# A change to a kernel

A Trainium2 kernel in raw Bass. Each change is traced through the code before it is run; then its result is given, and at the end why.

## The inputs

From the reference program:

~~~python
D_MODEL = 1024
BATCH = 1
SEQ = 512
DEPTH = 1
N_MIXERS = 2
D_FF = 4 * D_MODEL
EPS = 1e-6
GLA_HEADS = 4
GLA_DK = D_MODEL // 2
GLA_DV = D_MODEL
GLA_HEAD_K = GLA_DK // GLA_HEADS
GLA_HEAD_V = GLA_DV // GLA_HEADS
GLA_GATE_RANK = 16
GLA_GATE_NORM = 16.0
GLA_CHUNK = 64
GLA_IN = 2 * GLA_DK + 2 * GLA_DV + GLA_GATE_RANK
FOX_HEADS = 16
FOX_HEAD_DIM = D_MODEL // FOX_HEADS
FOX_BLOCK = 128
FOX_IN = 3 * D_MODEL + FOX_HEADS + D_MODEL
GDN_HEAD_K = 128
GDN_HEAD_V = 128
GDN_HEADS = D_MODEL // GDN_HEAD_V
GDN_CONV = 4
GDN_CHUNK = 64
GDN_QK_DIM = GDN_HEADS * GDN_HEAD_K
GDN_V_DIM = GDN_HEADS * GDN_HEAD_V
GDN_CONV_DIM = 2 * GDN_QK_DIM + GDN_V_DIM
ATT_HEAD_DIM = 128
ATT_HEADS = D_MODEL // ATT_HEAD_DIM
ATT_KV_HEADS = 2
ATT_Q_DIM = ATT_HEADS * ATT_HEAD_DIM
ATT_KV_DIM = ATT_KV_HEADS * ATT_HEAD_DIM
IDX_HEADS = 8
IDX_DIM = 64
TOPK_MAX = 256
Q_BLOCK = 128
ROPE_THETA = 500000.0
ROPE_FRACTION = 4
D_FF_2 = 4 * D_MODEL
_drawn_inputs = setup_inputs
def setup_inputs(seed=0):
    out = dict(first_inputs(seed))
    for name, value in second_inputs(seed + 1).items():
        if name != "x":
            out[name + "_2"] = value
    return out
def setup_inputs(seed=0):
    import zlib
    import numpy as np
    out = dict(_drawn_inputs(seed))
    spreads = {}
    factors = {'norm_mix_g_2': 3.689,
     'gdn_norm_g_2': 7.784,
     'q_norm_g_2': 8.0,
     'k_norm_g_2': 8.0,
     'norm_mlp_g_2': 11.252}
    for name, (base, spread) in spreads.items():
        noise = np.random.default_rng([zlib.crc32(name.encode()), seed]).standard_normal(out[name].shape)
        drawn = base * np.exp(spread * noise) if base else spread * noise
        out[name] = __import__('jax').numpy.asarray(drawn.astype(out[name].dtype))
    for name, factor in factors.items():
        out[name] = (out[name] * factor).astype(out[name].dtype)
    return out
~~~

## The kernel

This version passes the check below. Parts that the changes do not touch are left out, as marked.

~~~python
from contextlib import ExitStack
import numpy as np
import concourse.bass as bass
from concourse import mybir
F32 = mybir.dt.float32
F32R = mybir.dt.float32r
U32 = mybir.dt.uint32
ALU = mybir.AluOpType
ACT = mybir.ActivationFunctionType
AX = mybir.AxisListType
P = 128
SEQ, D, DFF = 512, 1024, 4096
KT = D // P
TT = SEQ // P
# ... lines 15 to 75 left out
def build(nc, t, out, const_square, const_wide, upto=99):
    with ExitStack() as ctx:
# ... lines 78 to 118 left out
        def tiles(ap, n=TT):
            return ap.rearrange("p (t c) -> p t c", t=n)
# ... lines 121 to 150 left out
        def dve_split(dve, q):
            dve.wait_ge(s["w_hi_ready"], q.n + 1)
            dve.tensor_tensor(w_lo[q.par][:], raw[q.par][:], w_hi[q.par][:].bitcast(F32),
                              ALU.subtract).then_inc(s["w_ready"], 1)
# ... lines 155 to 343 left out
        def dve_gates(dve):
            q = Panel(N_GK, 0, 0, 0)
            dve_split(dve, q.next())
# ... lines 347 to 353 left out
            dve_split(dve, Panel(N_GLA, 12, 0, 1))
# ... lines 355 to 449 left out
        def act_gla(act):
# ... lines 451 to 484 left out
            def body(hp2, e, front):
                h = 2 * hp2 + e
                yb = head_in[e][:, 2:4]
                def q(u):
                    return Panel(N_GLA, 12, hp2, 6 * (e + 1) + u)
# ... lines 490 to 492 left out
                for xh in range(2):
                    act.wait_ge(s["vt_ps"], 2 * h + xh + 1)
                    act.copy(v_tok[:, :, xh * P:(xh + 1) * P], tiles(b[4 + xh][:])).then_inc(s["vt_sb"], 1)
# ... lines 496 to 508 left out
                act.copy(kd_tok, tiles(b[2][:])).then_inc(s["kdt_sb"], 1)
# ... lines 510 to 529 left out
        def dve_gla(dve):
# ... lines 531 to 548 left out
            for u in range(6):
                q = Panel(N_GLA, 12, 0, u)
                if u:
                    dve_split(dve, q.next())
# ... lines 553 to 557 left out
            def body(hp2, e, front):
                h = 2 * hp2 + e
                gate, yb = head_in[e][:, 4:6], head_in[e][:, 2:4]
                def q(u):
                    return Panel(N_GLA, 12, hp2, 6 * (e + 1) + u)
                exponent(h, 2)
                dve.wait_ge(s["slev"], NL * h + 1)
                dve.tensor_tensor(a_t, tiles(b[0][:]), mask(0), ALU.mult).then_inc(s["at_r"], 1)
                if front:
                    dve_split(dve, q(1))
                for lv in range(LEVELS):
# ... lines 569 to 573 left out
                    dve.tensor_tensor(tiles(sm[:, lv % 2]), tiles(b[(lv + 1) % 2][:]), mask(lv + 1),
                                      ALU.mult).then_inc(s["sm_r"], 1)
                    if front and lv % 2 == 0:
                        dve_split(dve, q(2 + lv // 2))
                if front:
                    evac(h + 1, e + 1, 2, q(2))
                    dve_split(dve, q(5))
# ... lines 581 to 592 left out
                if front:
                    evac(h + 1, e + 1, 4, q(4))
                    dve_split(dve, q(6))
# ... lines 596 to 617 left out
        def pool_gla(pool):
            with pool.Fori(0, GLA_H // 2) as hp2:
                for e in range(2):
                    h = 2 * hp2 + e
                    qf, kf = head_in[e][:, 0], head_in[e][:, 1]
                    def add(lv):
                        pool.wait_ge(s["sm_r"], LEVELS * h + lv + 1)
                        pool.wait_ge(s["at_r"], NL * h + lv + 1)
                        pool.tensor_tensor(a_t, a_t, tiles(sm[:, lv % 2]), ALU.add).then_inc(s["at_r"], 1)
# ... lines 627 to 670 left out
        def dve_wout(dve, base, i, gain):
            for k in range(KT):
                q = Panel(base, 0, 0, k)
                dve_split(dve, q.next())
# ... lines 675 to 727 left out
        def dve_mlp(dve, base, i):
            n = KT * GROUPS * i
            def group(g, last):
                for u in range(16):
                    q = Panel(base, 16, g, u)
                    if not (last and i == 1 and u == 15):
                        dve_split(dve, q.next())
# ... lines 735 to 817 left out
        def act_out(act, k):
            act.wait_ge(s["y_ps"], k + 1)
            act.copy(y_tok[:, :, k * P:(k + 1) * P], tiles(b[2 + k % 2][:])).then_inc(s["y_sb"], 1)
# ... lines 821 to 968 left out
        def act_in1(act):
            dst = [small, ik] + [iqs[:, j] for j in range(4)] + [ak[:, 0], ak[:, 1], av[:, 0], av[:, 1]]
            for u in range(10):
# ... lines 972 to 977 left out
                if u == 1:
                    act.wait_ge(s["wt_ps"], 1)
                    act.mul(w_tok, tiles(b[0][:])[:, :, 64:64 + IDX_H], (IDX_H * IDX_D) ** -0.5).then_inc(s["wt_sb"], 1)
# ... lines 981 to 994 left out
            for i in range(2):
                act.wait_ge(s["av_ps"], i + 1)
                act.copy(v_key[i], tiles(b[2 + i][:])).then_inc(s["av_sb"], 1)
# ... lines 998 to 1019 left out
        def dve_in1(dve):
            dve.memset(gb[0:64, :], 0.0).then_inc(s["z_b"], 1)
            for u in range(10):
                dve_split(dve, Panel(N_IN1, 0, 0, u).next())
# ... lines 1024 to 1223 left out
        dec = take(TT, P)
        ek = take(SEQ)
        a_tr = take(TT, P)
# ... lines 1227 to 1230 left out
        vb_tok, kbe_tok = tiles(rr[:, 0]), tiles(rr[:, 1])
# ... lines 1232 to 1242 left out
        sems("c_chain oo_c ub0 c_in c_y c_s tz_t tz_d pick_r bc_ps bc_sb eg_r l_sq l_ss l_ln l_r l_y kb_r vb_r "
             "dm_a dm_b dm_c dec_r ek_a ek_b ek_c kk_ps kk_r qk_ps qk_r kbe_r qd_r tok_ps tok_sb al_r yy_ps y_sb2 "
# ... lines 1245 to 1264 left out
        def pe_gdn(pe):
# ... lines 1266 to 1272 left out
            def body(hp2, e, front):
# ... lines 1274 to 1288 left out
                for bk, rhs, done in ((b[4], kb, s["kk_ps"]), (b[5], qn, s["qk_ps"])):
# ... lines 1290 to 1300 left out
                for lv in range(LEVELS):
# ... lines 1302 to 1315 left out
                    if lv == 0:
                        pe.wait_ge(s["kk_r"], h + 1)
# ... lines 1318 to 1334 left out
                    if lv == 1:
                        pe.wait_ge(s["qk_r"], h + 1)
# ... lines 1337 to 1377 left out
                pe.wait_ge(s["qk_r"], h + 1)
                if front:
                    pe.wait_ge(s["l_ln"], 2 * h + 3)
                for tt in range(TT):
                    last = pe.matmul(b[3][:, tt * P:(tt + 1) * P], v_new[:, tt, :], dec[:, tt, :],
# ... lines 1383 to 1409 left out
        def act_gdn(act):
# ... lines 1411 to 1430 left out
            def body(hp2, e, front):
# ... lines 1432 to 1434 left out
                def q(u):
                    return Panel(N_GDN, 10, hp2, 5 * (e + 1) + u)
                def tanh(u, src):
                    act_tanh(act, 10 * hp2 + 5 * (e + 1) + u, (e + 1 + u) % 2, src)
                def tok(i):
                    act.wait_ge(s["tok_ps"], 3 * h + i + 1)
                    act.copy((vb_tok, kbe_tok, kdec_tok)[i], tiles(b[(4, 5, 4)[i]][:])).then_inc(s["tok_sb"], 1)
# ... lines 1442 to 1468 left out
                for f in range(2):
                    act.copy(u_m[:, 2 * f:2 * f + 2], tiles(b[2 * f + 1][:])[:, 2 * f:2 * f + 2]).then_inc(s["u_sb"], 1)
# ... lines 1471 to 1491 left out
                if front:
                    act.wait_ge(s["ek_a"], g + 1)
                    act.activation(ek, ek, ACT.Exp, scale=-1.0).then_inc(s["ek_b"], 1)
                act.wait_ge(s["oo_ss"], h + 1)
                act.activation(r_o, b[0][:], ACT.Ln, scale=1.0 / P, bias=eps[:]).then_inc(s["oo_ln"], 1)
                act.wait_ge(s["oo_ln"], h + 2)
                act.activation(r_o, r_o, ACT.Exp, scale=-0.5).then_inc(s["oo_r"], 1)
                if front:
                    wait_panel(act, q(4))
                    tanh(4, g_bank[q(4).par][:])
                act.wait_ge(s["oo_y4"], h + 1)
                act.mul(m_hi[:, bass.ds(h, 1)].rearrange("p a t -> p (a t)"), y_o, 0.5).then_inc(s["oo_hi"], 1)
            gdn_heads(act, body)
        def act_decays(act, g):
            act.wait_ge(s["dm_b"], g + 1)
            act.activation(dec, dec, ACT.Exp).then_inc(s["dm_c"], 1)
            act.activation(eg_b, gc_b, ACT.Exp).then_inc(s["eg_r"], 1)
        def dve_gdn(dve):
            dve.memset(ub[:, 0:CONV - 1], 0.0).then_inc(s["memsets"], 1)
            dve.sem_inc(s["ub0"], 1)
            dve.sem_inc(s["gdn_done"], 1)
            dve.wait_ge(s["memsets"], 4)
            def head(hp2, e):
                g = 2 * hp2 + e
                o = 3 * (e % 2)
                def picks():
                    for i in range(2):
                        dve.tensor_copy(pick[0:40, i], ident[0:40, bass.ds(32 * i + g, 1)].broadcast_to([40, P])
                                        ).then_inc(s["pick_r"], 1)
                def conv(u, steps):
                    y = qkv[:, o + u]
                    for jj in steps:
                        w = conv_w[:, bass.ds(jj * 24 + u * 8 + g, 1)]
                        if jj == 0:
                            dve.wait_ge(s["c_in"], 3 * g + u + 1)
                            dve.tensor_scalar(y, ub[:, 0:SEQ], w, None, ALU.mult).then_inc(s["c_chain"], 1)
                        else:
                            dve.wait_ge(s["c_chain"], 9 * g + 3 * u + jj)
                            dve.scalar_tensor_tensor(y, ub[:, jj:jj + SEQ], w, y, ALU.mult, ALU.add
                                                     ).then_inc(s["c_chain"] if jj < CONV - 1 else s["c_y"], 1)
                        if jj == CONV - 1:
                            dve.wait_ge(s["c_y"], 3 * g + u + 1)
                            dve.sem_inc(s["ub0"], 1)
                def tanh_in(u):
                    i = 10 * hp2 + 5 * e + u
                    dve.wait_ge(s["tz_t"], i + 1)
                    return tz[:, (5 * e + u) % 2], i
                def silu(u):
                    y = qkv[:, o + u]
                    th, i = tanh_in(u)
                    dve.scalar_tensor_tensor(y, th, 1.0, y, ALU.add, ALU.mult).then_inc(s["c_s"], 1)
                    dve.wait_ge(s["c_s"], 3 * g + u + 1)
                    dve.sem_inc(s["tz_d"], 1)
                def gate_z(q):
                    th, i = tanh_in(3)
                    dve.scalar_tensor_tensor(zg[:, e % 2], th, 1.0, g_bank[q.par][:], ALU.add, ALU.mult).then_inc(s["tz_d"], 1)
                    dve.wait_ge(s["tz_d"], i + 1)
                    dve.sem_inc(bank_free[q.par], 1)
                def gate_a(q):
                    th, i = tanh_in(4)
                    dve.sem_inc(bank_free[q.par], 1)
                    dve.wait_ge(s["tz_d"], i)
                    dve.scalar_tensor_tensor(zg[:, e % 2], th, 1.0, zg[:, e % 2], ALU.add, ALU.mult).then_inc(s["tz_d"], 1)
                def decays():
                    dve.wait_ge(s["bc_sb"], 2 * g + 2)
                    g_tok = gb_tok[:, :, bass.ds(g, 1)].broadcast_to([P, TT, P])
                    dve.tensor_tensor(dec, tiles(gc_b), g_tok, ALU.subtract).then_inc(s["dm_a"], 1)
                    dve.wait_ge(s["dm_a"], g + 1)
                    dve.tensor_scalar(dec, dec, 0.0, None, ALU.min).then_inc(s["dm_b"], 1)
                def to_end():
                    ends = gc_b.rearrange("p (c t) -> p c t", t=CHUNK)
                    dve.tensor_tensor(ek.rearrange("p (c t) -> p c t", t=CHUNK), ends,
                                      ends[:, :, CHUNK - 1:CHUNK].broadcast_to([P, NCH, CHUNK]), ALU.subtract).then_inc(s["ek_a"], 1)
                def l2(i):
                    f = (0.5 * P ** -0.5, 0.5)[i]
                    dve.wait_ge(s["l_r"], 2 * g + 2)
                    dve.scalar_tensor_tensor(qkv[:, o + i], qkv[:, o + i], f, rr[:, i], ALU.mult, ALU.mult).then_inc(s["l_y"], 1)
                def beta_k():
                    dve.wait_ge(s["l_y"], 2 * g + 1)
                    dve.tensor_tensor(kb, qkv[:, o + 1], be_b, ALU.mult).then_inc(s["kb_r"], 1)
# ... lines 1572 to 1577 stand in the diff
            for u in range(5):
                q0 = Panel(N_GDN, 10, 0, u)
                dve_split(dve, q0.next())
                if u < 3:
                    conv(u, range(CONV))
                    silu(u)
                elif u == 3:
                    gate_z(q0)
                else:
                    gate_a(q0)
            decays()
            to_end()
            l2(1)
# ... lines 1591 to 1614 stand in the diff
                                      ALU.subtract).then_inc(s["t_r"], 1)
                if front:
                    dve.wait_ge(s["bc_ps"], 2 * h + 2)
                    picks()
                    conv(0, (0,))
                for lv in range(1, LEVELS):
                    for f in range(2):
                        dve.wait_ge(s["z_ps"], 2 * (LEVELS - 1) * h + 2 * (lv - 1) + f + 1)
                        dve.wait_ge(s["t_r"], NT * h + 4 + 2 * (lv - 1) + (f if lv > 1 else 0))
                        o = 0 if lv < LEVELS - 1 else 2
                        dve.tensor_tensor(t_all[:, 4 * f + o:4 * f + 4], t_all[:, 4 * f + o:4 * f + 4],
                                          tiles(b[2 * f + 1][:])[:, o:], ALU.subtract).then_inc(s["t_r"], 1)
                    if front:
                        if lv < 4:
                            conv(0, (lv,))
                        if lv == 2:
                            dve_split(dve, q(2))
                        if lv == 4:
                            silu(0)
                dve.wait_ge(s["u_sb"], 3 * h + 3)
                for c in range(NCH):
                    r = slice(CHUNK * (c % 2), CHUNK * (c % 2) + CHUNK)
                    if c == 0:
                        dve.tensor_copy(v_new[r, 0], u_m[r, 0]).then_inc(s["vn_r"], 1)
                    else:
                        dve.wait_ge(s["ws_ps"], (NCH - 1) * h + c)
                        dve.tensor_tensor(v_new[r, c // 2], u_m[r, c // 2], b[5][r, 0:P], ALU.subtract).then_inc(s["vn_r"], 1)
                    if front:
                        if c < 2:
                            conv(1, (2 * c,))
                        elif c == 3:
                            silu(1)
                        elif c in (4, 5):
                            conv(2, (2 * (c - 4),))
                    if c < NCH - 1:
                        dve.wait_ge(s["kv_ps"], (NCH - 1) * h + c + 1)
                        e1 = CHUNK * (c + 1) - 1
                        if c == 0:
                            dve.tensor_copy(st[:, 1], b[0][:, 0:P]).then_inc(s["st2"], 1)
                        else:
                            dve.wait_ge(s["st2"], (NCH - 1) * h + c)
                            dve.scalar_tensor_tensor(st[:, (c + 1) % 2], st[:, c % 2], eg_b[:, e1:e1 + 1], b[0][:, 0:P],
                                                     ALU.mult, ALU.add).then_inc(s["st2"], 1)
                    if front:
                        if c < 2:
                            conv(1, (2 * c + 1,))
                        elif c == 2:
                            dve_split(dve, q(3))
                        elif c in (4, 5):
                            conv(2, (2 * (c - 4) + 1,))
                        elif c == 6:
                            dve_split(dve, q(4))
                dve.wait_ge(s["oo_ps"], h + 1)
                if front:
                    decays()
                    l2(1)
                    beta_k()
                    l2(0)
                dve.tensor_copy(y_m, tiles(b[3][:])).then_inc(s["oo_c"], 1)
                dve.wait_ge(s["oo_c"], 3 * h + 1)
                yv = y_m.rearrange("p t (e c) -> p t e c", e=2)
                dve.tensor_tensor(yv[:, 1:, 0], yv[:, 1:, 0], tiles(b[1][:])[:, 1:, 0:CHUNK], ALU.add).then_inc(s["oo_c"], 1)
                dve.tensor_tensor(yv[:, :, 1], yv[:, :, 1], tiles(b[2][:])[:, :, 0:CHUNK], ALU.add).then_inc(s["oo_c"], 1)
# ... lines 1678 to 1683 stand in the diff
                dve.wait_ge(s["tz_d"], 10 * hp2 + 5 * e + 5)
                dve.scalar_tensor_tensor(y_o, y_m.rearrange("p t c -> p (t c)"), gains[:, G_GDN:G_GDN + 1], zg[:, e],
# ... lines 1686 to 1692 stand in the diff
                dve.wait_ge(s["oo_y3"], h + 1)
                dve.tensor_tensor(y_o, y_o, o_att[:, bass.ds(h, 1)].rearrange("p a t -> p (a t)"), ALU.add).then_inc(s["oo_y4"], 1)
                dve.wait_ge(s["oo_y4"], h + 1)
                if front:
                    gate_a(q(4))
                dve.wait_ge(s["oo_hi"], h + 1)
                dve.scalar_tensor_tensor(m_lo[:, bass.ds(h, 1)].rearrange("p a t -> p (a t)"), y_o, 0.5,
                                         m_hi[:, bass.ds(h, 1)].rearrange("p a t -> p (a t)").bitcast(F32),
                                         ALU.mult, ALU.subtract).then_inc(s["gdn_done"], 1)
            gdn_heads(dve, body)
        def pool_gdn(pool):
            with pool.Fori(0, GDN_H // 2) as hp2:
                for e in range(2):
                    h = 2 * hp2 + e
                    qn, kn = qkv[:, 3 * e], qkv[:, 3 * e + 1]
                    pool.wait_ge(s["dm_c"], h + 1)
                    pool.tensor_tensor(dec, dec, mask(LEVELS + 1), ALU.mult).then_inc(s["dec_r"], 1)
                    for lv in range(LEVELS):
                        pool.wait_ge(s["kk_r"], h + 1)
                        if lv >= 2:
                            pool.wait_ge(s["yy_ps"], 2 * LEVELS * h + 2 * lv - 2)
                            if lv == 2:
                                pool.wait_ge(s["t_r"], NT * h + 2)
                        pool.tensor_tensor(tiles(a_lv[:, lv % 2]), a_tr, mask(lv + 1), ALU.mult).then_inc(s["al_r"], 1)
                        if lv == 1:
                            pool.wait_ge(s["kb_r"], h + 1)
                            pool.wait_ge(s["eg_r"], h + 1)
                            pool.tensor_tensor(kbe, kb, eg_b, ALU.mult).then_inc(s["kbe_r"], 1)
                        if lv == 2:
                            pool.wait_ge(s["ek_b"], h + 1)
                            pool.wait_ge(s["l_y"], 2 * h + 2)
                            pool.tensor_tensor(ek, ek, kn, ALU.mult).then_inc(s["ek_c"], 1)
                    pool.tensor_tensor(q_dec, qn, eg_b, ALU.mult).then_inc(s["qd_r"], 1)
        at[0] = 0
        rl, sq, down = take(2, SEQ), take(2, SEQ), take(2, SEQ)
        mlp_sq, mlp_acc, r_sqr = take(2, SEQ), take(SEQ), take(SEQ)
        assert at[0] <= norms0
        at[0] = norms0
        y_tok = take(TT, D)
        block = ctx.enter_context(nc.Block())
        @block.sync
        def _(sp):
            sp_start(sp)
            sp_gla(sp)
            sp_panels(sp, N_WO0, rows(t["l0_w_out"]))
            sp_mlp(sp, N_FF0, t["l0_w_ff1"], t["l0_w_ff2"])
            sp_in1(sp)
            sp_gdn(sp)
            sp_panels(sp, N_WO1, rows(t["w_out_2"][0]))
            sp_mlp(sp, N_FF1, t["w_mlp_up_2"][0], t["w_mlp_down_2"][0])
            sp_out(sp)
        @block.tensor
        def _(pe):
            pe_start(pe)
            pe_norm(pe)
            pe.wait_ge(s["memsets"], 3)
            fence(pe, 1)
            pe_gates(pe)
            pe_gla(pe)
            pe.wait_ge(s["gla_done"], GLA_H + 1)
            fence(pe, 2)
            pe_wout(pe, N_WO0, 0)
            pe_mlp(pe, N_FF0, 0, KT)
            fence(pe, 3)
            pe_two_norms(pe)
            pe_in1(pe)
            pe_att(pe)
            fence(pe, 4)
            pe_gdn(pe)
            pe.wait_ge(s["gdn_done"], GDN_H + 1)
            fence(pe, 5)
            pe_wout(pe, N_WO1, 1)
            pe_mlp(pe, N_FF1, 1, 3 * KT)
            pe_out(pe, KT - 1)
        @block.scalar
        def _(act):
            act_start(act)
            act_split(act, Panel(N_GK, 0, 0, 0))
            fence(act, 1)
            act_norm(act)
# ... lines 1773 to 1788 left out
        def _(dve):
            dve_start(dve)
            dve_split(dve, Panel(N_GK, 0, 0, 0))
# ... lines 1792 to 1840 left out
~~~

## The check

Each version is built for the chip and then run in the instruction-level simulator with its race detector on. The run must end, and the outputs must be finite and agree with the reference within bounds. A version can fail by a data race, a semaphore race, a deadlock, NaN or inf, wrong values, a read of memory that it has not written, or a refusal by the build. The simulator fills memory that was never written with NaN and refuses most reads of bytes that still belong to an earlier tile.

## Change 1, to the kernel above

~~~diff
--- before.py
+++ after.py
@@ -1572,6 +1572,13 @@
                 def beta_v():
                     dve.scalar_tensor_tensor(qkv[:, o + 2], qkv[:, o + 2], 0.5, be_b, ALU.mult, ALU.mult).then_inc(s["vb_r"], 1)
                 return picks, conv, silu, gate_z, gate_a, decays, to_end, l2, beta_k, beta_v
+            def products(g):
+                dve.wait_ge(s["kk_ps"], g + 1)
+                dve.wait_ge(s["dec_r"], g + 1)
+                dve.tensor_tensor(a_tr, tiles(b[4][:]), dec, ALU.mult).then_inc(s["kk_r"], 1)
+                dve.wait_ge(s["kk_r"], g + 1)
+                dve.wait_ge(s["qk_ps"], g + 1)
+                dve.tensor_tensor(dec, tiles(b[5][:]), dec, ALU.mult).then_inc(s["qk_r"], 1)
             picks, conv, silu, gate_z, gate_a, decays, to_end, l2, beta_k, beta_v = head(0, 0)
             picks()
             dve.wait_ge(s["w_ready"], N_GDN + 3)
@@ -1591,24 +1598,19 @@
             beta_k()
             l2(0)
             beta_v()
+            products(0)
             def body(hp2, e, front):
                 h = 2 * hp2 + e
                 picks, conv, silu, gate_z, gate_a, decays, to_end, l2, beta_k, beta_v = head(hp2, e + 1)
                 def q(u):
                     return Panel(N_GDN, 10, hp2, 5 * (e + 1) + u)
-                if front:
-                    dve_split(dve, q(1))
-                dve.wait_ge(s["kk_ps"], h + 1)
-                dve.wait_ge(s["dec_r"], h + 1)
-                dve.tensor_tensor(a_tr, tiles(b[4][:]), dec, ALU.mult).then_inc(s["kk_r"], 1)
-                dve.wait_ge(s["kk_r"], h + 1)
-                dve.wait_ge(s["qk_ps"], h + 1)
-                dve.tensor_tensor(dec, tiles(b[5][:]), dec, ALU.mult).then_inc(s["qk_r"], 1)
                 eye = ident[:].unsqueeze(1).broadcast_to([P, 2, P])
                 dve.wait_ge(s["al_r"], LEVELS * h + 1)
                 for f in range(2):
                     dve.tensor_tensor(t_all[:, 4 * f + 2:4 * f + 4], eye, tiles(a_lv[:, 0])[:, 2 * f:2 * f + 2],
                                       ALU.subtract).then_inc(s["t_r"], 1)
+                if front:
+                    dve_split(dve, q(1))
                 for f in range(2):
                     dve.wait_ge(s["yy_ps"], 2 * LEVELS * h + f + 1)
                     dve.tensor_tensor(t_all[:, 4 * f:4 * f + 2], eye, b[2 * f][:, 0:2 * P].rearrange("p (t c) -> p t c", t=2),
@@ -1678,6 +1680,7 @@
                 dve.wait_ge(s["oo_c"], 3 * h + 3)
                 dve.sem_inc(s["oo_y1"], 1)
                 if front:
+                    gate_z(q(3))
                     to_end()
                     silu(2)
                     beta_v()
@@ -1686,7 +1689,7 @@
                                          ALU.mult, ALU.mult).then_inc(s["oo_y2"], 1)
                 if front:
                     dve_split(dve, q(5))
-                    gate_z(q(3))
+                    products(h + 1)
                 dve.wait_ge(s["oo_y2"], h + 1)
                 dve.wait_ge(s["oo_r"], h + 1)
                 dve.tensor_tensor(y_o, y_o, r_o, ALU.mult).then_inc(s["oo_y3"], 1)
~~~

### Trace

1. The diff, hunk by hunk.
   - Hunk 1 adds `products(g)`. It reads banks `b[4]` and `b[5]`, writes `a_tr` and `dec`, waits on `kk_ps`, `dec_r` and `qk_ps`, and increments `kk_r` and `qk_r`.
   - Hunk 2 calls `products(0)` in the prologue, drops the same block from the head of `body`, and moves `dve_split(dve, q(1))` below the two `t_r` writes.
   - Hunk 3 puts `gate_z(q(3))` before `to_end()` and `silu(2)`. It touches `zg`, `tz`, `g_bank`, `tz_d` and `bank_free`.
   - Hunk 4 replaces the old `gate_z(q(3))` with `products(h + 1)`, before `oo_y3`.

2. Removed block against added block. The removed waits were `kk_ps` at h+1, `dec_r` at h+1, `kk_r` at h+1 and `qk_ps` at h+1. `products(g)` carries the same four with g in place of h. Head 0 is served by `products(0)`, and head h+1 by `products(h + 1)` inside `if front`. One `kk_r` and one `qk_r` per head remain, so the counts hold.

3. Can `products(h + 1)` overwrite `a_tr` while Pool still multiplies it for head h? Pool runs in order, and its `dec_r` for head h+1 follows all its `al_r` instructions of head h. DVE has also already passed `u_sb` and `oo_ps` for head h, which depend on the consumed `a_lv` levels through `yy_ps` and `z_ps`. That closes the reuse as far as printed lines show.

4. Is `dec` free? `decays()` for h+1 already writes it after `dve.wait_ge(s["oo_ps"], h + 1)`. `products(h + 1)` then waits for `dec_r` at h+2, after Pool's mask multiply. The operand forms are unchanged from the removed block: each `tensor_tensor` has one PSUM input and one SBUF input, so both are legal. The PE lines that fill `b[4]` and `b[5]` for h+1 are partly left out and are not guessed at.

5. The moved split: `dve_split(dve, q(1))` now follows the `al_r` wait. That wait depends on Pool's level 0, which needs `kk_r`, now produced earlier. Nothing printed makes level 0 depend on panel q(1).

6. Now `gate_z`. In `body` the helpers come from `head(hp2, e + 1)`, so it writes `zg[:, (e+1) % 2]`. The later `y_o` instruction reads `zg[:, e]`, the other half. No clobber there.

7. Does the `tz_d` arithmetic still hold? Within `head`, each `silu(u)` adds one by `dve.sem_inc(s["tz_d"], 1)`, `gate_z` adds one, and `gate_a` adds one: five per head. In the prologue:
   - `silu` 0, 1, 2 take the count to 3.
   - `gate_z` has i = 3 and takes it to 4; its wait `dve.wait_ge(s["tz_d"], i + 1)` asks for 4, exactly met.
   - `gate_a` has i = 4, waits for 4, and makes it 5.
   The body's `dve.wait_ge(s["tz_d"], 10 * hp2 + 5 * e + 5)` asks for 5 at hp2 = 0, e = 0, which agrees with no other increments.

8. First body trip, h = 0, front true, helper head 1. `silu(0)` at `lv == 4` makes 6, and `silu(1)` at `c == 3` makes 7. No `silu(2)` occurs in the chunk loop; c 4 and 5 only run `conv(2, ...)`. Then `gate_z(q(3))` runs with i = 5 + 3 = 8. It waits `tz_t` ≥ 9. If that is met, its instruction raises `tz_d` from 7 to 8.
   Next comes `dve.wait_ge(s["tz_d"], i + 1)`, which needs 9.

9. Who could supply the ninth? `silu(2)` stands after `gate_z` and `to_end()` on the same DVE queue, and `gate_a(q(4))` later still. The Trainium skill describes the VectorE queue as strict FIFO, so neither can pass the wait. ACT's use of `tz_d` lies in left-out lines; step 7's exact balance leaves no spare increment, since a spare one would let the waits pass before the named consumer had finished. The old order ran `silu(2)` first, giving 8, then `gate_z` giving 9.

10. Could ACT also stall on `tanh(3)` before that? `tz` is double-buffered, so tanh 8 reuses the slot of tanh 6, already consumed by `silu(1)`. Whether or not it stalls, DVE does not advance past step 8's wait.

11. Weighing: the copies in steps 2 to 6 give no certain fault. The `tz_d` wait of 9 against a count of 8 is met in the first body trip on every schedule, so DVE is expected to stop there and the other engines behind it. A deadlock is forecast.

Verdict before the run: it deadlocks (chance of passing: 3 in 100).

### Result

The version deadlocked.

~~~text
DeadlockException: Deadlock detected!
simulate(): machine quiescent with 12 timeline(s) still parked — deadlock:
  Core 0: DVE waits for an instruction of its own.
  The program has branches, so an instruction said to be still to come may never run.
  Core 0: DVE is stuck at I-10164 (EventSemaphore, just before kernel.py:1563): gk_ps (Sem129) is 8 and must be >= 9. DVE I-9961 (EventSemaphore, just before kernel.py:1627) adds 1 on each pass of its loop, and DVE is stuck in that loop at I-10164; 14 more instructions would add to it.
  Core 0: ACT is stuck at I-7657 (Activation, kernel.py:1494): kdt_ps (Sem153) is 1 and must be >= 2. DVE I-10165 (TensorTensor, kernel.py:1563) would add 1, but comes 1 instruction after I-10164, where DVE is stuck; 2 more instructions would add to it.
~~~

## Trying a fix

Steps 8 and 9 found this. Sem129, printed under the alias `gk_ps`, is `tz_d`: 8 against 9, just before line 1563, the instruction of `to_end()`. ACT's Sem153 at line 1494 is `ek_a`, 1 against 2, which that instruction would raise.

~~~diff
--- before.py
+++ after.py
@@ -1681,8 +1681,8 @@
                 dve.sem_inc(s["oo_y1"], 1)
                 if front:
-                    gate_z(q(3))
                     to_end()
                     silu(2)
                     beta_v()
+                    gate_z(q(3))
                 dve.wait_ge(s["tz_d"], 10 * hp2 + 5 * e + 5)
                 dve.scalar_tensor_tensor(y_o, y_m.rearrange("p t c -> p (t c)"), gains[:, G_GDN:G_GDN + 1], zg[:, e],
~~~

`silu(2)` now brings `tz_d` to 8 and `gate_z` to 9, so the wait is met; `gate_a` makes 10. The bank is still released before `dve_split(dve, q(5))` and `products(h + 1)`, as the change wanted. The stuck run shows that tanh 8 had arrived already. The risk left is a second fault around the early products or the moved q(1) split, where PE's order is partly left out. Chance of passing: 82 in 100.

The patched version passed the check.

The run confirms that the order `silu(2)`, `gate_z(q(3))` ends the hang and hid no second fault in the simulator; the patched version was not run on a chip. The patch cures the fault. It gives up `gate_z` ahead of `to_end()`, `silu(2)` and `beta_v()`. A place right after `silu(2)` meets the same count. The messages print other names for the two semaphores, but the code places them: the wait of `gate_z` on `tz_d` is the one just before line 1563 in the first body trip, with 8 against 9, and line 1563 is the instruction that raises `ek_a`.

## Why change 1 failed

The deciding rule is the code's own count: `gate_z` waits for `i + 1` on `tz_d`, an absolute value that includes one increment from each of the three silus of its head. The Trainium skill's page on PSUM calls the VectorE queue strict FIFO, so a silu placed later cannot supply it. Before the change, `silu(2)` stood above `gate_z(q(3))` in `body`, as it still does in the prologue. A chip would hang too (not run).

The trace in hindsight. Step 8 decided it by its count, and step 9 closed it by queue order. Step 9 leaned on left-out ACT lines and on a balance argument for the absence of other increments; the result settles that doubt, since the count stood one short with no extra. Step 10 left an ACT stall open: ACT instead stopped at its `ek_a` wait, behind `to_end()`. Steps 3 and 4 also rested partly on unseen lines; the patched version, which keeps `products`, ran clean in the simulator.

To carry over. When a step is moved earlier on an in-order queue and waits for an absolute count, recount the increments that now precede it, leaving out those by the same engine's steps it was moved past.
